# Window extraction rewritten: a row-block input layout, full-row staging tiles and indirect scatter stores with computed row indices

A Trainium2 kernel in Tile, reviewed for correctness before it was run.

## The reference

~~~python
import numpy as np
def setup_inputs():
    batch, c, h, w = (16, 64, 64, 64)
    window_size = 8
    stride = 4
    return {'x': np.random.randn(batch, c, h, w).astype(np.float32), 'window_size': window_size, 'stride': stride}
def reference(x: np.ndarray, window_size: int, stride: int) -> np.ndarray:
    batch, c, h, w = x.shape
    n_h = (h - window_size) // stride + 1
    n_w = (w - window_size) // stride + 1
    result = np.zeros((batch, n_h, n_w, c, window_size, window_size), dtype=np.float32)
    for i in range(n_h):
        for j in range(n_w):
            h_start = i * stride
            w_start = j * stride
            result[:, i, j] = x[:, :, h_start:h_start + window_size, w_start:w_start + window_size].copy()
    return result
import numpy as _np_drawn
_drawn = setup_inputs
def setup_inputs():
    _np_drawn.random.seed(192896458)
    return _drawn()
~~~

## The kernel before

This version passed the check below.

~~~python
from contextlib import ExitStack
import concourse.bass as bass
import concourse.tile as tile
from concourse import bass_utils, mybir
from concourse._compat import with_exitstack
@with_exitstack
def kernel_body(
    ctx: ExitStack,
    tc: tile.TileContext,
    x: bass.AP,
    window_size: int,
    stride: int,
    out: bass.AP,
):
    nc = tc.nc
    P = nc.NUM_PARTITIONS
    B, C, H, W = x.shape
    Bo, NH, NW, Co, WSo, WSo2 = out.shape
    WS = int(window_size)
    ST = int(stride)
    assert Bo == B and Co == C and WSo == WS and WSo2 == WS
    f32 = mybir.dt.float32
    CHI = P // B
    CLO = C // CHI
    assert CHI * B == P and CLO * CHI == C
    lpool = ctx.enter_context(tc.tile_pool(name="lpool", bufs=1))
    gpool = ctx.enter_context(tc.tile_pool(name="gpool", bufs=28))
    L = lpool.tile([P, CLO, H, W], f32)
    HHALF = H // 2
    x_v = x.rearrange("b (ch cl) h w -> b ch cl h w", ch=CHI)
    nc.scalar.dma_start(out=L[:, :, 0:HHALF, :], in_=x_v[:, :, :, 0:HHALF, :])
    nc.scalar.dma_start(out=L[:, :, HHALF:H, :], in_=x_v[:, :, :, HHALF:H, :])
    for i in range(NH):
        for j in range(NW):
            g = gpool.tile([P, CLO, WS, WS], f32, name="g")
            src = L[:, :, i * ST : i * ST + WS, j * ST : j * ST + WS]
            nc.vector.tensor_copy(out=g[:, :, :, :], in_=src)
            nc.sync.dma_start(out=out[:, i, j, :, :, :], in_=g[:, :, :, :])
_INS = ['x', 'window_size', 'stride']
_OUTS = [((16, 15, 15, 64, 8, 8), 'float32')]
_NUMBERS = {'window_size': 8, 'stride': 4}
def kernel(**inputs):
    import numpy as _np
    import concourse.bacc as _bacc
    import concourse.tile as _tile
    from concourse import mybir as _mybir
    from concourse.bass_utils import run_bass_kernel_spmd as _run
    nc = _bacc.Bacc("TRN2", target_bir_lowering=False, num_devices=1)
    arrays, args = {}, []
    for name in _INS:
        if name in _NUMBERS:
            args.append(_NUMBERS[name])
            continue
        a = _np.ascontiguousarray(inputs[name])
        if a.dtype.kind in "iu":
            a = a.astype(_np.int64)
        arrays[f"in_{name}_dram"] = a
        args.append(nc.dram_tensor(f"in_{name}_dram", a.shape, _mybir.dt.from_np(a.dtype), kind="ExternalInput").ap())
    for i, (shape, dtype) in enumerate(_OUTS):
        dt = _mybir.dt.from_np(_np.dtype(dtype))
        args.append(nc.dram_tensor(f"out_{i}_dram", shape, dt, kind="ExternalOutput").ap())
    with _tile.TileContext(nc) as tc:
        kernel_body(tc, *args)
    r = _run(nc, [arrays], core_ids=[0])
    got = tuple(r.results[0][f"out_{i}_dram"] for i in range(len(_OUTS)))
    return got[0]
~~~

## The change

The rewrite aims to store each window as one contiguous 16 KiB output row per partition instead of many short runs. The input is laid out by channel half, batch and block of 16 image rows. ScalarE and VectorE gather all 64 channels of a window into one of four staging tiles, and a partition shuffle fetches rows that lie in the next block. GpSimd then scatters 128 rows at a time through precomputed indices, with out-of-range indices masking rows that are not wanted. The first four column positions are handled per batch half, so stores can start before the whole input has arrived.

~~~diff
--- before.py
+++ after.py
@@ -19,24 +19,117 @@
     WS = int(window_size)
     ST = int(stride)
     assert Bo == B and Co == C and WSo == WS and WSo2 == WS
     f32 = mybir.dt.float32
-    CHI = P // B
-    CLO = C // CHI
-    assert CHI * B == P and CLO * CHI == C
+    i32 = mybir.dt.int32
+    ALU = mybir.AluOpType
+    CH = 2
+    HQ = P // (B * CH)
+    CL = C // CH
+    RB = H // HQ
+    NSLOT = RB // ST
+    NWIN = NH * NW
+    CFREE = C * WS * WS
+    HP = P // CH
+    YB = 8
+    NY = B // YB
+    QP = YB * HQ
+    assert HQ == 4 and WS == 2 * ST and QP == 32 and NSLOT == 4
     lpool = ctx.enter_context(tc.tile_pool(name="lpool", bufs=1))
-    gpool = ctx.enter_context(tc.tile_pool(name="gpool", bufs=28))
-    L = lpool.tile([P, CLO, H, W], f32)
-    HHALF = H // 2
-    x_v = x.rearrange("b (ch cl) h w -> b ch cl h w", ch=CHI)
-    nc.scalar.dma_start(out=L[:, :, 0:HHALF, :], in_=x_v[:, :, :, 0:HHALF, :])
-    nc.scalar.dma_start(out=L[:, :, HHALF:H, :], in_=x_v[:, :, :, HHALF:H, :])
-    for i in range(NH):
-        for j in range(NW):
-            g = gpool.tile([P, CLO, WS, WS], f32, name="g")
-            src = L[:, :, i * ST : i * ST + WS, j * ST : j * ST + WS]
-            nc.vector.tensor_copy(out=g[:, :, :, :], in_=src)
-            nc.sync.dma_start(out=out[:, i, j, :, :, :], in_=g[:, :, :, :])
+    ipool = ctx.enter_context(tc.tile_pool(name="ipool", bufs=1))
+    gpool = ctx.enter_context(tc.tile_pool(name="gpool", bufs=1))
+    L = lpool.tile([P, CL, RB, W], f32)
+    x_v = x.rearrange("(y b) (ch cl) (hq r) w -> ch y hq b cl (r w)", y=NY, ch=CH, hq=HQ)
+    SMALL = 4
+    def load(eng, ch, y, q, c0, c1):
+        p0 = ch * HP + y * QP + q
+        eng.dma_start(out=L[p0 : p0 + QP - HQ + 1 : HQ, c0:c1, :, :], in_=x_v[ch, y, q, :, c0:c1, :])
+    for y in range(NY):
+        for q in range(HQ):
+            load(nc.sync, 0, y, q, SMALL, CL)
+            load(nc.gpsimd, 0, y, q, 0, SMALL)
+            load(nc.gpsimd, 1, y, q, 0, CL)
+    def itile(name):
+        return ipool.tile([P, 1], i32, name=name)
+    pi, tb, tq, tc_, th, idx, idx_y0, idx_y1, idx_lo, idx_hi = (
+        itile(n) for n in ("pi", "tb", "tq", "tc", "th", "idx", "idx_y0", "idx_y1", "idx_lo", "idx_hi")
+    )
+    FAR = float(2 * B * NWIN)
+    nc.gpsimd.iota(pi[:, :], pattern=[[0, 1]], base=0, channel_multiplier=1)
+    def bits(d, shift, mask):
+        nc.vector.tensor_scalar(out=d[:, :], in0=pi[:, :], scalar1=shift, scalar2=mask, op0=ALU.logical_shift_right, op1=ALU.bitwise_and)
+    def mul(d, a, m):
+        nc.vector.tensor_scalar(out=d[:, :], in0=a[:, :], scalar1=float(m), scalar2=None, op0=ALU.mult)
+    def tt(d, a, b, op):
+        nc.vector.tensor_tensor(out=d[:, :], in0=a[:, :], in1=b[:, :], op=op)
+    bits(tb, 2, B - 1)
+    bits(tq, 0, HQ - 1)
+    bits(tc_, 6, 1)
+    mul(tb, tb, NWIN)
+    mul(th, tq, NSLOT * NW)
+    tt(tb, tb, th, ALU.add)
+    mul(th, tc_, NW)
+    tt(idx, tb, th, ALU.add)
+    bits(th, 5, 1)
+    mul(th, th, FAR)
+    tt(idx_y0, idx, th, ALU.add)
+    nc.vector.tensor_scalar(out=th[:, :], in0=th[:, :], scalar1=-1.0, scalar2=FAR, op0=ALU.mult, op1=ALU.add)
+    tt(idx_y1, idx, th, ALU.add)
+    nc.vector.tensor_scalar(out=tq[:, :], in0=tq[:, :], scalar1=float(HQ - 1), scalar2=FAR, op0=ALU.is_equal, op1=ALU.mult)
+    tt(th, tc_, tq, ALU.mult)
+    tt(idx_hi, idx, th, ALU.add)
+    nc.vector.tensor_scalar(out=tc_[:, :], in0=tc_[:, :], scalar1=-1.0, scalar2=1.0, op0=ALU.mult, op1=ALU.add)
+    tt(th, tc_, tq, ALU.mult)
+    tt(idx_lo, tb, th, ALU.add)
+    mul(th, tc_, NW)
+    tt(idx_lo, idx_lo, th, ALU.add)
+    o_v = out.rearrange("b i j c r w -> (b i j) (c r w)")
+    nxt = [min(p + 1, 31) for p in range(32)]
+    NG = 4
+    G = [gpool.tile([P, C, WS, WS], f32, name=f"G{n}") for n in range(NG)]
+    def scatter(g, ix, j, s):
+        st = nc.gpsimd.indirect_dma_start(
+            out=o_v,
+            out_offset=bass.IndirectOffsetOnAxis(ap=ix[:, 0:1], axis=0),
+            in_=g.rearrange("p c r w -> p (c r w)"),
+            in_offset=None,
+            element_offset=(s * NW + j) * CFREE,
+            bounds_check=B * NWIN - 1,
+            oob_is_err=False,
+        )
+        tc.declare_no_dep(st.ins, group="stores", reason="each store writes rows of its own")
+        tc.add_to_no_dep_group("stores", st.ins)
+    def fill(g, half, s, j, lo, n, copies):
+        d = slice(half * HP + lo, half * HP + lo + n)
+        cols = slice(j * ST, j * ST + WS)
+        for ch in (half, 1 - half):
+            f = slice(ch * HP + lo, ch * HP + lo + n)
+            cs = slice(ch * CL, (ch + 1) * CL)
+            copy = copies[ch != half]
+            if s < NSLOT - 1:
+                copy(out=g[d, cs, :, :], in_=L[f, :, s * ST : s * ST + WS, cols])
+            else:
+                copy(out=g[d, cs, 0:ST, :], in_=L[f, :, s * ST : RB, cols])
+                nc.vector.stream_shuffle(out=g[d, cs, ST:WS, :], in_=L[f, :, 0:ST, cols], mask=nxt)
+    act, dve = nc.scalar.copy, nc.vector.tensor_copy
+    EARLY = 4
+    for y in range(NY):
+        for j in range(EARLY):
+            for half in range(CH):
+                fill(G[j % NG], half, half, j, y * QP, QP, (act, dve))
+            scatter(G[j % NG], (idx_y0, idx_y1)[y], j, 0)
+    units = [(j, s) for j in range(NW) for s in (0, 2) if s or j >= EARLY]
+    for n, (j, s) in enumerate(units):
+        g = G[(EARLY + n) % NG]
+        if s == 0:
+            for half in range(CH):
+                fill(g, half, s + half, j, 0, HP, (act, dve))
+            scatter(g, idx, j, s)
+        else:
+            turn = j % 2
+            fill(g, turn, s, j, 0, HP, (act, act))
+            fill(g, 1 - turn, s + 1, j, 0, HP, (dve, dve))
+            scatter(g, (idx_hi, idx_lo)[turn], j, s)
 _INS = ['x', 'window_size', 'stride']
 _OUTS = [((16, 15, 15, 64, 8, 8), 'float32')]
 _NUMBERS = {'window_size': 8, 'stride': 4}
 def kernel(**inputs):
~~~

## The check

The check is the build for the chip, then a run in the instruction-level simulator with its race detector on. The run must end, and the outputs must be finite and agree with the reference within bounds. The ways it can end:

A. it passes
B. a data race: two accesses to the same memory (SBUF, PSUM or DRAM) that nothing orders, a PSUM bank conflict among them
C. a semaphore race: a wait that different increments can meet, or an increment or clear that is not ordered with a wait and can change what the wait sees
D. deadlock or hang: instructions wait on each other for ever, whether the build finds the cycle, the simulator stops, or the run times out
E. NaN or inf turns up in an output or on the way
F. wrong values: finite, but they differ from the reference by more than the check allows
G. a read of memory that was never written or still holds another tile's data, or an access out of bounds
H. the build refuses the kernel: no space, an operand or instruction that the hardware rules do not allow, or a check of the builder such as low-precision accumulation
I. the chip stops the program with an error

## The review, before the run

**Layout and loads.** Partition p = 64·ch + 32·y + 4·b + q. `L[p0 : p0 + QP - HQ + 1 : HQ, ...]` gives p0, p0+4 … p0+28, which is eight partitions. `x_v[ch, y, q]` is [8, c, 1024] in the same element order. The shapes differ in rank, but the earlier kernel's DMAs also differed in shape and passed. Sync brings half 0, channels 4–31. GpSimd brings half 0, channels 0–3, and all of half 1. Every byte of `L` is written once.

**Space.** `L` takes 32·16·64·4 B = 128 KiB and four `G` tiles take 64 KiB. The ten index tiles are tiny. The total is about 192.3 KiB, under the roughly 208 KiB that the Trainium skill's "SBUF — State Buffer" page calls usable. All tiles have distinct names, so `bufs=1` makes nothing share a slot and no slot wait exists.

**Indices.** The output row is 225·batch + 15·i + j with i = 4q + slot.
- `tb` = 225·((p>>2)&15) + 60q, where bits 5:2 are y·8+b, the batch.
- `idx` adds 15·ch, matching `fill(..., s + half, ...)`.
- `idx_y0` and `idx_y1` add 7200 to the other batch half.
- `idx_hi` drops ch=1, q=3. `idx_lo` drops ch=0, q=3 and moves the +15 to half 0, matching `turn`.
- Each dropped index is at least 7200, above the bound 3599.
- The largest row kept is 3375+180+30+14 = 3599.
- All values are below 2^24, so fp32 arithmetic is exact.

**Coverage.** There are 8 early stores and 26 units. Slots 0/1 and 2/3 are each done for all 15 j. Only i = 15 is masked, and no row is written twice.

**Fills.** `d` and `f` start at 0 or 64 with 64 partitions, or at a quadrant start with 32. Free patterns have at most three dimensions. For s = 3, rows 12–15 come from the own block and `nxt` takes p+1 within the quadrant. That is the same batch's q+1 for q < 3, and the wrong q = 3 rows are the masked ones. No VectorE instruction has two large SBUF inputs in different quadrants.

**Ordering of `G`.** A refill writes what the previous scatter reads whole, so Tile orders it after that store. The scatter follows all of its fills. `declare_no_dep` names the group "stores" only, and it holds only stores. It therefore removes store-against-store order on `out`, not fill-against-store order. No hand-written semaphore and no PSUM are involved.

**Doubtful place 1: unordered stores.** Every scatter names all of `o_v` as destination, and the stores are deliberately unordered. The rows really written are disjoint by the arithmetic above. A detector using resolved addresses, or honouring the declaration, finds nothing. One that takes the static pattern would report a race. The Trainium skill's "DMA: Bandwidth & Descriptors" page requires unique scatter indices within one DMA. They are unique among the kept rows here.

**Doubtful place 2: first early stores (least trust).** `scatter(G[j % NG], (idx_y0, idx_y1)[y], j, 0)` with y = 0 passes all 128 partitions of `G`. Only 0–31 and 64–95 have been written, so the other 64 rows hold NaN. Their indices exceed the bound and `oob_is_err=False` drops them, so no NaN reaches `out`. `G` is the first owner of its bytes, so nothing belongs to an earlier tile. Only a check on the whole source operand would object. For y = 1 the tile is fully written.

**Builder.** The remaining risk is API acceptance: `element_offset`, a stepped partition slice in a DMA, and `stream_shuffle` from partition 64 to 0 with 64 partitions. The start partitions are aligned, and the element offset (at most 44 rows) keeps every kept row inside the tensor.

Chances: A 0.67, B 0.09, C 0.01, D 0.02, E 0.05, F 0.03, G 0.06, H 0.06, I 0.01.

Forecast: A

## The result

The version read memory that it had not written, or went out of bounds.

~~~text
RuntimeError: Attempt to read data for sbuf tensor G0_121 (id: 17) accessed memory that's partially uninitialized
~~~

## The repair

A later version passed the same check. Against the failing version:

~~~diff
--- before.py
+++ after.py
@@ -111,15 +111,23 @@
                 copy(out=g[d, cs, 0:ST, :], in_=L[f, :, s * ST : RB, cols])
                 nc.vector.stream_shuffle(out=g[d, cs, ST:WS, :], in_=L[f, :, 0:ST, cols], mask=nxt)
     act, dve = nc.scalar.copy, nc.vector.tensor_copy
-    EARLY = 4
+    EARLY = 3
+    assert EARLY < NG
+    for t in range(NG):
+        for half in range(CH):
+            p0 = half * HP + (QP if t < EARLY else 0)
+            nc.vector.memset(G[t][p0 : p0 + QP, :, :, :], 0.0)
+    t = 0
     for y in range(NY):
         for j in range(EARLY):
             for half in range(CH):
-                fill(G[j % NG], half, half, j, y * QP, QP, (act, dve))
-            scatter(G[j % NG], (idx_y0, idx_y1)[y], j, 0)
+                fill(G[t % NG], half, half, j, y * QP, QP, (act, dve))
+            scatter(G[t % NG], (idx_y0, idx_y1)[y], j, 0)
+            t += 1
     units = [(j, s) for j in range(NW) for s in (0, 2) if s or j >= EARLY]
-    for n, (j, s) in enumerate(units):
-        g = G[(EARLY + n) % NG]
+    for j, s in units:
+        g = G[t % NG]
+        t += 1
         if s == 0:
             for half in range(CH):
                 fill(g, half, s + half, j, 0, HP, (act, dve))
~~~

## Which parts matter

Each of these was run through the same check:

- only the part of the repair at lines 114 to 114 (from `EARLY = 4`) of the failing version: passed the check

## Why

The fault is in the early stores of the first batch half:

`fill(G[j % NG], half, half, j, y * QP, QP, (act, dve))`
`scatter(G[j % NG], (idx_y0, idx_y1)[y], j, 0)`

Take the first trip, y = 0 and j = 0, with HP = 64 and QP = 32.
- For half 0 the destination slice `d` is partitions 0–31.
- For half 1 it is partitions 64–95.
- Each `fill` covers all 64 channels, because its loop visits both channel halves, and s is 0 or 1, so the plain copy branch writes all eight rows.

After both fills, 64 partitions of `G[0]` are written in full. Partitions 32–63 and 96–127 have had no writer.

The scatter then reads `in_=g.rearrange("p c r w -> p (c r w)")`, which names all 128 partitions. Half of that operand is unwritten. This matches the tool's words: tensor `G0_121` is "partially uninitialized".

The message does not name the instruction, but only `scatter` reads a `G` tile; the fills only write it. By the next scatter of `G[0]`, at y = 1 and j = 0, the other two quadrants have been filled. So the first scatter is the one. `G[1]`, `G[2]` and `G[3]` meet the same condition in the following trips.

The unwritten partitions carry `idx_y0` entries of at least 7200, above the bound of 3599. `oob_is_err=False` drops their destination rows. That mask governs what is stored. It does not shorten the source operand, and the check was made on the source.

The part run alone is the replacement at `EARLY = 4`, which passed. It brings in `EARLY = 3`, the assert, the memset loop and `t = 0`. By the count above, the lines that matter are the memsets.
- For t = 0, 1, 2 they zero partitions 32–63 and 96–127, exactly the quadrants the y = 0 fills leave out.
- For t = 3 they zero 0–31 and 64–95. In the part run alone this does nothing useful. `G[3]` is first used by unit (j = 0, s = 2), whose fills write all 128 partitions.

In the part run alone `t = 0` is also unused, and the assert holds (3 < 4) and changes nothing.

The changes from `G[j % NG]` and `G[(EARLY + n) % NG]` to `G[t % NG]`, with the `t += 1` lines, are not needed for the pass. They alter which staging tile each store from y = 1 on takes. In the full repair `G[3]` serves y = 1, j = 0, which fills only 32–63 and 96–127. That is why its memset covers the other two quadrants.

The memsets cure the read itself: every byte the store names now has a writer. They do not change the intended output, since the zeroed rows are the ones the indices drop. The repaired versions use the same `idx_y0` and `idx_y1` and give right values, which agrees with the mask working.

The runs do not separate `EARLY = 3` from the memsets. By the count above, keeping `EARLY = 4` and zeroing partitions 32–63 and 96–127 of all four tiles should be enough (not run).

## On a chip

By the code, the fault should do no harm on a chip: the unwritten partitions would hold whatever SBUF held before, and their rows are dropped by indices above `bounds_check`. This rests on the code's index arithmetic and on the repaired version passing in the simulator; no run on a chip is shown.

## The review in hindsight

The review found the exact place and named it as deserving the least trust: the y = 0 scatter "passes all 128 partitions of `G`" while "Only 0–31 and 64–95 have been written, so the other 64 rows hold NaN." Its count of the partitions was right.

Nothing in the next two sentences was shown wrong: "Their indices exceed the bound and `oob_is_err=False` drops them, so no NaN reaches `out`." followed by "Only a check on the whole source operand would object." The error was in the weight: the review treated that check as unlikely without grounds and gave G 0.06.

The code gave no support for that weight. `in_=g.rearrange("p c r w -> p (c r w)")` states a read of the whole tile, and `in_offset=None` gives the source no index. A scatter's read of never-written source memory is a failure in itself here, whether or not the value is stored. Having written that 64 rows hold NaN and are named by an operand, the review should have forecast G.

## What to carry to other kernels

When a store masks rows by out-of-range indices, check the source operand separately from the destination. The mask decides what lands, but the simulator still counted the whole source tile as read. In any change that starts work on part of a tile early, list which partitions each producer has written before the first consumer, and compare that list with the consumer's full access pattern. Writing the missing partitions once, before that first consumer, was part of the change that made the check pass here.
